# A change to a kernel

A Trainium2 kernel in raw Bass. Each change is traced through the code before it is run; then its result is given, and at the end why.

## The inputs

From the reference program:

~~~python
D_MODEL = 1024
BATCH = 1
SEQ = 256
DEPTH = 2
DEC_BATCH = 8
DEC_SEQ = 4
PAST_LEN = 2048
PAGE_SIZE = 128
D_MIX = D_MODEL
D_A = D_MIX // 4
D_B = D_MIX // 4
D_C = D_MIX // 4
D_D = D_MIX - D_A - D_B - D_C
CONV_A_W = 31
CONV_C_W = 3
CHUNK = 128
N_HEADS_B = 4
HD_B = D_B // N_HEADS_B
POOL_WINDOWS = (2, 4, 8, 16)
N_POOL_GROUPS = 4
POOL_GC = D_D // N_POOL_GROUPS
POOL_PAST = 15
D_IN = 2 * D_A + 2 * D_B + 3 * D_C + D_D
SPLIT_POINTS = (D_A, 2 * D_A, 2 * D_A + D_B, 2 * D_A + 2 * D_B, 2 * D_A + 2 * D_B + D_C,
                2 * D_A + 2 * D_B + 2 * D_C, 2 * D_A + 2 * D_B + 3 * D_C)
D_FF = (7 * D_MODEL) // 2
N_EXPERTS = 8
TOP_K = 2
MOE_BLOCK = 128
N_DENSE = (DEPTH + 1) // 2
N_MOE = DEPTH // 2
ALPHA = (2.0 * DEPTH) ** 0.25
BETA = (8.0 * DEPTH) ** -0.25
LN_EPS = 1e-5
kernel_name = "hymba_conv_gmlp_pool_deepnorm_decode"
~~~

The reference program's inputs, by name, type and shape:

~~~text
x_prompt: float32 [1, 256, 1024]
x_sample: float32 [8, 4, 1024]
state_conv_a: float32 [2, 8, 30, 256]
state_conv_c: float32 [2, 8, 2, 256]
state_pool_d: float32 [2, 8, 15, 256]
ln_in_g: float32 [1024]
ln_in_b: float32 [1024]
w_in: float32 [2, 1024, 2048]
conv_a_w: float32 [2, 31, 256]
conv_a_b: float32 [2, 256]
ln_a_g: float32 [2, 256]
ln_a_b: float32 [2, 256]
ln_v_g: float32 [2, 256]
ln_v_b: float32 [2, 256]
w_s: float32 [2, 4, 128, 128]
b_s: float32 [2, 4, 128]
conv_c_w: float32 [2, 3, 256]
w_pool: float32 [2, 4, 64, 64]
pool_scale: float32 [2, 256]
w_out: float32 [2, 1024, 1024]
ln_mix_g: float32 [2, 1024]
ln_mix_b: float32 [2, 1024]
w_ff_gate: float32 [1, 1024, 3584]
w_ff_up: float32 [1, 1024, 3584]
w_ff_down: float32 [1, 3584, 1024]
w_router: float32 [1, 1024, 8]
w_e_gate: float32 [1, 8, 1024, 3584]
w_e_up: float32 [1, 8, 1024, 3584]
w_e_down: float32 [1, 8, 3584, 1024]
ln_ffn_g: float32 [2, 1024]
ln_ffn_b: float32 [2, 1024]
~~~

## The kernel

This version passes the check below. Parts that the changes do not touch are left out, as marked.

~~~python
from contextlib import ExitStack
import numpy as np
import concourse.bass as bass
from concourse import mybir
ALU = mybir.AluOpType
ACT = mybir.ActivationFunctionType
AX_X = mybir.AxisListType.X
F32 = mybir.dt.float32
F32R = mybir.dt.float32r
I32 = mybir.dt.int32
P = 128
DEPTH, D_MODEL, SEQ, DEC_BATCH, DEC_SEQ = 2, 1024, 256, 8, 4
N_SAMPLE = DEC_BATCH * DEC_SEQ
TOKENS = SEQ + N_SAMPLE
KB = D_MODEL // P
MB = 2
# ... lines 17 to 19 left out
D_FF, N_EXPERTS = 3584, 8
# ... lines 21 to 23 left out
TT = 3
# ... lines 25 to 36 left out
MAX_EXTRA = 2 * TOKENS // (W + 1)
# ... lines 38 to 47 left out
VEC_ALL = 2 * KB + DEPTH * VEC_LAYER
# ... lines 49 to 51 left out
CST_ALL = sum(n for _, n in CST)
# ... lines 53 to 59 left out
def vec_at(name, layer=None):
# ... lines 61 to 75 left out
def build(nc, t_in, t_out):
    ctx = ExitStack()
    with ctx:
# ... lines 79 to 98 left out
        vec = sb("vec", [P, VEC_ALL])
        cst = sb("cst", [P, CST_ALL])
# ... lines 101 to 104 left out
        ws_s = sb("ws_s", [N_SAMPLE, DEPTH, HEADS, N_SAMPLE])
        bs = sb("bs", [P, DEPTH, MB, TOKENS])
        w_pool = sb("w_pool", [P, DEPTH, MB, P])
# ... lines 108 to 113 left out
        bank = [ctx.enter_context(nc.psum_tensor(f"bank{i}", [P, 512], F32)) for i in range(8)]
# ... lines 115 to 133 left out
        v_tok, at = part(work, at, TT, MB * P)
        assert at <= FB * TOKENS
        dd = sig
# ... lines 137 to 168 left out
        def const(name, dims=None):
            a, n = cst_at(name)
            v = cst[:, a:a + n]
            return v.rearrange("p (a b) -> p a b", a=dims) if dims else v
        ident = const("ident")
        before = const("before")
        ring_in = [sem(f"ring_in{i}") for i in range(SLOTS)]
        x_in, vec_in, cst_in, par_in = sem("x_in"), sem("vec_in"), sem("cst_in"), sem("par_in")
        past_a, past_c, past_d = sem("past_a"), sem("past_c"), sem("past_d")
        ones_ready, setup = sem("ones_ready"), sem("setup")
# ... lines 179 to 182 left out
        z_ready, z_act, z_dve = sem("z_ready"), sem("z_act"), sem("z_dve")
        conv_a, conv_c, gated_c = sem("conv_a"), sem("conv_c"), sem("gated_c")
        v_turned, v_tok_dve, v_tok_act = sem("v_turned"), sem("v_tok_dve"), sem("v_tok_act")
        mixed_b, b_sum, y_b = sem("mixed_b"), sem("b_sum"), sem("y_b")
        pool_step, mapped_d, y_d = sem("pool_step"), sem("mapped_d"), sem("y_d")
# ... lines 188 to 221 left out
        for layer in range(DEPTH):
            for j, c in enumerate(Z_CHUNKS):
                stream.append((in_chunk(t_in["w_in"][layer], c), z_ready, 16 * layer + FPC * (j + 1)))
            for j in range(KB // FPC):
                stream.append((in_chunk(t_in["w_out"][layer], j), proj_ready, KB * proj_uses + FPC * (j + 1)))
            proj_uses += 1
            if layer == 0:
                for g in range(GROUPS):
                    stream.append((in_chunk(t_in["w_ff_gate"][0], g), gate_ready, FPC * (g + 1)))
                    stream.append((in_chunk(t_in["w_ff_up"][0], g), up_ready, FPC * (g + 1)))
                for g in range(GROUPS):
                    done = (down_chunk, FPC * (g + 1)) if g < GROUPS - 1 else (proj_ready, 8 * proj_uses + 8)
                    stream.append((down_rows(t_in["w_ff_down"][0], g), *done))
# ... lines 235 to 248 left out
            c = START + p
            eng.wait_ge(ring_in[c % SLOTS], i * (16 * CPI // SLOTS) + 16 * (c // SLOTS + 1))
        def slot_of(c):
            return ring[c % SLOTS][:, :].rearrange("p (k n) -> p k n", n=FPC * P)
        def down_of(c):
            return ring[c % SLOTS][:, :].rearrange("p (k n) -> p k n", n=D_MODEL)
        def before_split(p):
            return [(kind, g) for g in range(E_GROUPS) for kind, at in (
                ("silu", item_place["up", g, 1] + 2),
                ("act", item_place["up", g, 1] + 3),
                ("parts", item_place["gate", g + 1, 1] + 3 if g + 1 < E_GROUPS else CPI),
            ) if min(at, CPI) == p]
        CUT_AHEAD = 2
        def in_cuts(stage):
            return KB * ["in", "y0", "mix0", "ffn0", "y1"].index(stage)
        Y_ORDER = [6, 7, 4, 5, 2, 3, 0, 1]
        block = ctx.enter_context(nc.Block())
        @block.sync
        def _(sp):
# ... lines 268 to 273 stand in the diff
                slot = down_of(c) if src.shape[2] == D_MODEL else slot_of(c)
                sp.dma_start(slot, src).then_inc(ring_in[c % SLOTS], 16)
            names = {"gate": "w_e_gate", "up": "w_e_up", "down": "w_e_down"}
            def load_item(i, expert):
                for p, (kind, g, half) in enumerate(item_chunks):
                    c = START + p
                    sp.wait_ge(lo_done, i * CPI + (c - SLOTS + 1))
                    w = t_in[names[kind]][0]
                    if kind == "down":
                        rows = GC // 2
                        at = g * GC + half * rows
                        src = w[bass.ds(expert, 1), at:at + rows, :]
                        slot = down_of(c)
                    else:
                        rows = D_MODEL // 2
                        src = w[bass.ds(expert, 1), half * rows:(half + 1) * rows, g * GC:(g + 1) * GC]
                        slot = ring[c % SLOTS][:, :].rearrange("p (k n) -> p k n", n=GC)
                    src = src.rearrange("e (k p) n -> p (e k) n", p=P)
                    sp.dma_start(slot, src).then_inc(ring_in[c % SLOTS], 16)
            with sp.Fori(0, N_EXPERTS) as i:
                load_item(i, i)
            sp.wait_ge(table_ready, 1)
            n_items = sp.value_load(table[0:1, 0:1], min_val=N_EXPERTS, max_val=N_EXPERTS + MAX_EXTRA)
            with sp.If(n_items > N_EXPERTS):
                with sp.Fori(N_EXPERTS, n_items) as i:
                    expert = sp.value_load(table[0:1, bass.ds(i - (N_EXPERTS - 1), 1)],
                                           min_val=0, max_val=N_EXPERTS - 1)
                    load_item(i, expert)
            y_out = t_out["y_t"].rearrange("(k p) t -> p k t", p=P)
            for half in range(2):
                sp.wait_ge(ln_out, LN_AT["ffn1"] + 4 * (half + 1))
                sp.dma_start(y_out[:, 4 * half:4 * half + 4, :], h[:, 4 * half:4 * half + 4, :]).then_inc(st_y, 16)
            sp.wait_ge(st_y, 32)
        @block.tensor
        def _(pe):
            mm = nc.tensor.matmul
            def ln_sums(name, x, sq, weights, ready):
                n, nb = LNS.index(name), LN_BLOCKS[name]
                for b in range(nb):
                    ready(b)
                    last = mm(bank[6][:, 0:TOKENS], weights[:, :], x[:, b, :], start=(b == 0), stop=(b == nb - 1))
                last.then_inc(ln_mean, 1)
                yield
                for b in range(nb):
                    pe.wait_ge(ln_sq, LN_AT[name] + b + 1)
                    last = mm(bank[7][:, 0:TOKENS], weights[:, :], sq[:, b, :], start=(b == 0), stop=(b == nb - 1))
# ... lines 320 to 325 stand in the diff
                              ident[0:rows, 0:rows], start=True, stop=True)
                last.then_inc(ln_spread, 1)
                yield
            def large_ln(name, ready):
                for _ in ln_sums(name, r if name != "in" else h, sq_l, ones_model, ready):
                    pass
            def w_parts(out, c, at, hi, lo, first, last):
                w1, w2 = w_hi[c % SPLIT][:, at:at + P], w_lo[c % SPLIT][:, at:at + P]
                for n, (w, x) in enumerate(((w1, hi), (w1, lo), (w2, hi))):
                    ins = mm(out, w, x, start=(first and n == 0), stop=(last and n == 2), skip_group_check=True)
                return ins
            def z_block(layer, n, c0):
                if n % FPC == 0:
                    pe.wait_ge(lo_done, c0 + n // FPC + 1)
                if n >= 6:
                    if n - 6 in Z_BY_ACT:
                        pe.wait_ge(z_act, len(Z_BY_ACT) * layer + Z_BY_ACT.index(n - 6) + 1)
                    else:
# ... lines 344 to 348 left out
                    last = w_parts(bank[n % 6][:, 0:TOKENS], c0 + n // FPC, k * FPC * P + at, x_hi[:, k, :],
                                   x_lo[:, k, :], k == 0, k == KB - 1)
                last.then_inc(z_ready, 1)
            def mixer(layer, c0):
                name_v, name_a = f"v{layer}", f"a{layer}"
                ln_v = ln_sums(name_v, gv, sq_s, ones_mix,
                               lambda b: pe.wait_ge(z_act, 10 * layer + 3 + b))
                ln_a = ln_sums(name_a, acc_a, sq_s, ones_mix,
                               lambda b: (pe.wait_ge(conv_a, MB * TAPS_A * (layer + 1)),
                                          pe.wait_ge(summed_s, 2 * MB * (layer + 1))))
                for n in range(8):
                    z_block(layer, n, c0)
                next(ln_v)
                for n in range(8, 11):
                    z_block(layer, n, c0)
                next(ln_v)
                for n in range(11, 13):
                    z_block(layer, n, c0)
# ... lines 367 to 377 stand in the diff
                        last = nc.tensor.transpose(bank[6][:, t * 256 + b * P:t * 256 + (b + 1) * P],
                                                   vn[:, b, t * P:(t + 1) * P], ident)
                last.then_inc(v_turned, 1)
# ... lines 381 to 386 stand in the diff
                for b in range(MB):
                    for half in range(2):
                        head, lo = 2 * b + half, 64 * half
                        for t in range(2):
                            mm(bank[b][lo:lo + 64, t * P:(t + 1) * P], v_tok[:, t, head * 64:head * 64 + 64],
                               ws_t[:, layer, head, :], start=True, stop=True)
# ... lines 393 to 398 stand in the diff
                for d in range(KB):
                    if d % FPC == 0:
                        pe.wait_ge(lo_done, c1 + d // FPC + 1)
                    for j, k in enumerate(Y_ORDER):
                        if d == 0:
                            pe.wait_ge(in_lo_done, in_cuts(f"y{layer}") + j + 1)
                        if d == 0 and j == 0:
                            pe.wait_ge(ln_xn, LN_AT[name_a] + MB)
                        last = w_parts(bank[(6 + d) % 8][:, 0:TOKENS], c1 + d // FPC, k * FPC * P + d % FPC * P,
                                       x_hi[:, k, :], x_lo[:, k, :], j == 0, j == KB - 1)
                    last.then_inc(proj_ready, 1)
                return c1 + KB // FPC
            def dense(c0):
                for g in range(GROUPS):
                    for which, ready in ((0, gate_ready), (1, up_ready)):
                        c = c0 + 2 * g + which
                        pe.wait_ge(lo_done, c + 1)
                        for f in range(FPC * g, FPC * (g + 1)):
# ... lines 417 to 422 left out
                                               k * FPC * P + f % FPC * P, x_hi[:, k, :], x_lo[:, k, :],
                                               k == 0, k == KB - 1)
                            last.then_inc(ready, 1)
                c0 += 2 * GROUPS
                pe.wait_ge(act_done, FB)
                for f in range(FB):
                    c = c0 + f // FPC
                    if f % FPC == 0:
                        pe.wait_ge(lo_done, c + 1)
                    pe.wait_ge(act_lo_done, f + 1)
                    at = f % 2 * TOKENS
                    for d in range(KB):
                        last = w_parts(bank[(6 + d) % 8][:, 0:TOKENS], c, f % FPC * D_MODEL + d * P,
                                       ad_hi[:, at:at + TOKENS], ad_lo[:, at:at + TOKENS], f == 0, f == FB - 1)
                        if f == FB - 1:
                            last.then_inc(proj_ready, 1)
                    if f < FB - 1:
                        last.then_inc(down_chunk, 1)
# ... lines 441 to 451 stand in the diff
            large_ln("ffn0", lambda b: pe.wait_ge(r_ready, KB + b + 1))
            c = mixer(1, c)
            large_ln("mix1", lambda b: pe.wait_ge(r_ready, 2 * KB + b + 1))
            pe.wait_ge(ln_out, LN_AT["mix1"] + KB)
            for t in range(TT):
                rows = TILE_ROWS[t]
                for k in range(KB):
                    last = mm(bank[0][0:rows, t * 8:t * 8 + 8], h[:, k, t * P:t * P + rows], w_router[:, k, :],
                              start=(k == 0), stop=(k == KB - 1))
            last.then_inc(logits_ready, 1)
            for t in range(TT):
                rows = TILE_ROWS[t]
                for half in range(2):
                    for k in range(4):
                        last = nc.tensor.transpose(bank[2 + 2 * t + half][0:rows, k * P:(k + 1) * P],
                                                   h[:, 4 * half + k, t * P:t * P + rows], ident)
                    last.then_inc(h_turned, 1)
            pe.wait_ge(chosen_ready, 1)
            for t in range(TT):
                for s in range(t + 1):
                    mm(bank[1][:, t * 8:t * 8 + 8], (before if s == t else ones)[:, :], chosen[:, s, :],
                       start=(s == 0), stop=(s == t))
            for s in range(TT):
                last = mm(bank[1][:, 24:32], ones[:, :], chosen[:, s, :], start=(s == 0), stop=(s == TT - 1))
            last.then_inc(pos_ready, 1)
            def gather(n):
                pe.wait_ge(sel_ready, n + 1)
                for k in range(KB):
                    for t in range(TT):
                        rows = TILE_ROWS[t]
                        last = mm(bank[2 + k // 4][:, k % 4 * W:(k % 4 + 1) * W],
# ... lines 483 to 486 left out
            def parts(out, hi, lo, w_at, columns, first, last):
                slot = w_at % SPLIT
                for n, (x, w) in enumerate(((hi, w_hi), (hi, w_lo), (lo, w_hi))):
                    ins = mm(out, x, w[slot][:, columns], start=(first and n == 0), stop=(last and n == 2),
# ... lines 491 to 497 left out
            n_items = pe.value_load(table[0:1, 0:1], min_val=N_EXPERTS, max_val=N_EXPERTS + MAX_EXTRA)
            with pe.Fori(0, n_items) as i:
# ... lines 500 to 550 left out
                for d in range(KB):
# ... lines 552 to 557 left out
                    mm(bank[[2, 3, 6, 7][d % 4]][:, 0:TOKENS], y_tok[:, d * P:(d + 1) * P], scat[:, :],
                       start=True, stop=True).then_inc(scattered, 1)
            pe.wait_ge(added, n_items * KB + KB)
            large_ln("ffn1", lambda b: None)
        @block.scalar
        def _(act):
            A = nc.scalar.activation
            def v_at(name, layer, b):
                a = vec_at(name, layer) + b
                return vec[:, a:a + 1]
            def ln_squares(name, x, sq):
                for b in range(LN_BLOCKS[name]):
                    act.wait_ge(ln_xc, LN_AT[name] + b + 1)
                    A(sq[:, b, :], x[:, b, :], ACT.Square).then_inc(ln_sq, 1)
            def ln_gain(name, x, out, g, bias, func=ACT.Identity):
                for b in range(LN_BLOCKS[name]):
                    act.wait_ge(ln_xn, LN_AT[name] + b + 1)
                    A(out[:, b, :], x[:, b, :], func, scale=vec[:, g + b:g + b + 1],
                      bias=vec[:, bias + b:bias + b + 1]).then_inc(ln_out, 1)
            def z_out(layer, n, func, *outs):
                act.wait_ge(z_ready, 16 * layer + n + 1)
                b = bank[n % 6]
                if len(outs) == 1:
                    last = A(outs[0], b[:, 0:TOKENS], func)
                else:
                    A(outs[0], b[:, 0:SEQ], func)
                    last = A(outs[1], sample_cols(b), func)
                last.then_inc(z_act, 1)
            def cut(c):
# ... lines 587 to 592 left out
                A(w_hi[c % SPLIT][:, :], ring[c % SLOTS][:, :], ACT.Copy).then_inc(hi_done, 1)
            def cut_rows(x, ks):
                for k in ks:
                    A(x_hi[:, k, :], x[:, k, :], ACT.Copy).then_inc(in_hi_done, 1)
            def mixer(layer, c0):
                for b in range(MB):
                    z_out(layer, b, ACT.Sigmoid, sig[:, b, :])
                cut(c0 + 3)
                cut(c0 + 4)
                for b in range(MB):
                    z_out(layer, 4 + b, ACT.Gelu, gv[:, b, :])
                cut(c0 + 5)
                for b in range(MB):
                    z_out(layer, 6 + b, ACT.Gelu, gu[:, b, :])
                cut(c0 + 6)
                if layer:
                    act.wait_ge(pool_step, 8)
                    act.wait_ge(st_d, 64)
                for b in range(MB):
                    z_out(layer, 8 + b, ACT.Copy, prompt_of(ext_d, b, POOL_PAST),
                          samples_of(ext_d, b, POOL_PAST, POOL_PAST, POOL_PAST + DEC_SEQ))
                cut(c0 + 7)
                ln_squares(f"v{layer}", gv, sq_s)
                for b in range(MB):
                    z_out(layer, 10 + b, ACT.Copy, cc[:, b, :])
                cut(c0 + 8)
                ln_gain(f"v{layer}", gv, vn, vec_at("ln_v_g", layer), vec_at("ln_v_b", layer))
                cut(c0 + 9)
                cut(c0 + 10)
                act.wait_ge(summed_s, 2 * MB * (layer + 1))
                for b in range(MB):
                    act.wait_ge(mapped_d, 2 * layer + b + 1)
                    A(y[:, 6 + b, :], bank[4 + b][:, 0:TOKENS], ACT.Copy,
                      scale=v_at("pool_scale", layer, b)).then_inc(y_d, 1)
                act.wait_ge(v_turned, 2 * layer + 2)
                A(v_tok[0:N_SAMPLE, 2, :], bank[7][0:N_SAMPLE, 0:MB * P], ACT.Copy).then_inc(v_tok_act, 1)
                act.wait_ge(y_d, 2 * (layer + 1))
                cut_rows(y, [6, 7])
                ln_squares(f"a{layer}", acc_a, sq_s)
                act.wait_ge(z_dve, len(Z_BY_DVE) * (layer + 1))
                cut_rows(y, [4, 5])
                act.wait_ge(y_b, 2 * (layer + 1))
                cut_rows(y, [2, 3])
                ln_gain(f"a{layer}", acc_a, y, vec_at("ln_a_g", layer), vec_at("ln_a_b", layer), ACT.Silu)
                act.wait_ge(ln_out, LN_AT[f"a{layer}"] + MB)
                cut_rows(y, [0, 1])
                for c in range(c0 + 11, c0 + 15):
                    if c < START + CUT_AHEAD:
                        cut(c)
            def large_ln(name, g, bias, cut_after=False):
                x = h if name == "in" else r
                ln_squares(name, x, sq_l)
                if name == "in":
                    cut(0)
                    cut(1)
                for b in range(KB):
                    act.wait_ge(ln_xn, LN_AT[name] + b + 1)
                    A(h[:, b, :], x[:, b, :], ACT.Identity, scale=vec[:, g + b:g + b + 1],
                      bias=vec[:, bias + b:bias + b + 1]).then_inc(ln_out, 1)
# ... lines 652 to 657 left out
            act.wait_ge(vec_in, 16)
# ... lines 659 to 662 left out
            for g in range(GROUPS):
                for f in range(FPC * g, FPC * (g + 1)):
# ... lines 665 to 667 left out
                    A(gate_d[:, f % 2, :], bank[2 * (f % 3)][:, 0:TOKENS], ACT.Silu).then_inc(silu_done, 1)
                cut(DENSE_AT + 2 * g + 3)
                cut(DENSE_AT + 2 * g + 4)
            for g in range(GROUPS):
                for f in range(FPC * g, FPC * (g + 1)):
# ... lines 673 to 675 left out
                    A(ad_hi[:, f % 2 * TOKENS:(f % 2 + 1) * TOKENS], act_d[:, f, :], ACT.Copy).then_inc(act_hi_done, 1)
# ... lines 677 to 683 left out
            for t in range(TT):
                rows = TILE_ROWS[t]
                act.wait_ge(h_turned, 2 * t + 2)
                A(h_tok[0:rows, t, 512:1024], bank[3 + 2 * t][0:rows, :], ACT.Copy).then_inc(h_tok_act, 1)
            act.wait_ge(route, 5)
            A(col[:, 2, :], col[:, 2, :], ACT.Exp).then_inc(exp_done, 1)
            def tokens_hi(n):
                for half in range(2):
                    act.wait_ge(gathered, n * 2 + half + 1)
                    A(x_hi[:, 4 * half:4 * half + 4, 0:W], bank[2 + half][:, :].rearrange("p (k n) -> p k n", k=4),
                      ACT.Copy).then_inc(x_hi_done, 1)
            tokens_hi(0)
            act.wait_ge(table_ready, 1)
            n_items = act.value_load(table[0:1, 0:1], min_val=N_EXPERTS, max_val=N_EXPERTS + MAX_EXTRA)
            with act.Fori(0, n_items) as i:
                for p in range(CPI + 1):
                    for kind, g in before_split(p):
                        if kind == "silu":
# ... lines 702 to 704 left out
                            A(gate_e[:, g % 2, :], bank[2 * (g % 2)][:, :], ACT.Silu).then_inc(e_silu, 1)
                        if kind == "parts":
                            act.wait_ge(a_turned, i * E_GROUPS + g + 1)
                            A(a_hi, bank[6][:, :].rearrange("p (f n) -> p f n", f=GB),
                              ACT.Copy).then_inc(a_hi_done, 1)
                        if kind == "act" and g == 0:
                            act.wait_ge(sel_turned, i + 1)
                            A(scat[:, :], bank[7][:, 0:TOKENS], ACT.Copy).then_inc(scat_ready, 1)
                    if CUT_AHEAD <= p < CPI:
                        item_arrived(act, i, p)
                        act.wait_ge(chunk_done, i * CPI + p + 1)
                        A(w_hi[(START + p) % SPLIT][:, :], ring[(START + p) % SLOTS][:, :], ACT.Copy).then_inc(hi_done, 1)
                tokens_hi(i + 1)
                with act.If(i < n_items - 1):
                    for p in range(CUT_AHEAD):
                        item_arrived(act, i + 1, p)
                        act.wait_ge(chunk_done, i * CPI + CPI + p + 1)
                        A(w_hi[(START + p) % SPLIT][:, :], ring[(START + p) % SLOTS][:, :], ACT.Copy).then_inc(hi_done, 1)
                act.wait_ge(chunk_done, i * CPI + SPLIT + CPI)
                A(y_tok[:, 512:1024], bank[5][:, :], ACT.Copy).then_inc(yt_act, 1)
            large_ln("ffn1", vec_at("ln_ffn_g", 1), vec_at("ln_ffn_b", 1))
        @block.vector
        def _(dve):
            V = nc.vector
            def v_at(name, layer, b):
                a = vec_at(name, layer) + b
                return vec[:, a:a + 1]
# ... lines 732 to 747 left out
                n = LNS.index(name)
                dve.wait_ge(ln_var, n + 1)
                for t in range(TT):
                    rows = TILE_ROWS[t]
                    last = V.tensor_tensor_reduce(out=diag[0:rows, t, 0:rows], in0=bank[7][0:rows, t * P:t * P + rows],
                                                  in1=ident[0:rows, 0:rows], scale=1.0, scalar=LN_EPS, op0=ALU.mult,
                                                  op1=ALU.add, accum_out=var_tok[0:rows, t:t + 1])
                last.then_inc(ln_ve, 1)
            def ln_scale(name, x):
                dve.wait_ge(ln_spread, LNS.index(name) + 1)
                for b in range(LN_BLOCKS[name]):
                    V.tensor_tensor(x[:, b, :], x[:, b, :], bank[7][:, 0:TOKENS], ALU.mult).then_inc(ln_xn, 1)
            def residual(use, cuts={}):
                for d in range(KB):
                    dve.wait_ge(proj_ready, KB * use + d + 1)
                    V.scalar_tensor_tensor(out=r[:, d, :], in0=h[:, d, :], scalar=ALPHA,
                                           in1=bank[(6 + d) % 8][:, 0:TOKENS], op0=ALU.mult,
                                           op1=ALU.add).then_inc(r_ready, 1)
# ... lines 766 to 772 stand in the diff
                    n = 2 + b
                    dve.wait_ge(z_ready, 16 * layer + n + 1)
                    dve.wait_ge(z_act, 10 * layer + b + 1)
                    V.tensor_tensor(prompt_of(ext_a, b, PAST_A), bank[n % 6][:, 0:SEQ], sig[:, b, 0:SEQ], ALU.mult)
                    V.tensor_tensor(samples_of(ext_a, b, PAST_A, PAST_A, PAST_A + DEC_SEQ),
                                    sample_cols(bank[n % 6]), sample_cols(sig[:, b, :]),
                                    ALU.mult).then_inc(z_dve, 1)
                cut(c0 + 3)
                cut(c0 + 4)
                def gated():
                    dve.wait_ge(past_c, 64 * (layer + 1))
                    if layer:
                        dve.wait_ge(st_c, 64)
                    for b in range(MB):
                        n = 12 + b
                        dve.wait_ge(z_ready, 16 * layer + n + 1)
                        dve.wait_ge(z_act, 10 * layer + 9 + b)
                        V.tensor_tensor(prompt_of(ext_c, b, PAST_C), bank[n % 6][:, 0:SEQ], cc[:, b, 0:SEQ], ALU.mult)
                        V.tensor_tensor(samples_of(ext_c, b, PAST_C, PAST_C, PAST_C + DEC_SEQ),
# ... lines 792 to 821 left out
                dve.wait_ge(v_turned, 2 * layer + 1)
                V.tensor_copy(v_tok[:, 0:2, :], bank[6][:, :].rearrange("p (t n) -> p t n", t=2)).then_inc(v_tok_dve, 1)
                n_out = LEN_C - PAST_C
                for tap in range(TAPS_C):
                    for b in range(MB):
                        w = v_at("conv_c_w", layer, tap * MB + b)
                        src, out = ext_c[:, b, tap:tap + n_out], acc_c[:, b, 0:n_out]
                        if tap == 0:
                            dve.wait_ge(z_dve, 6 * layer + 3 + b)
                            V.tensor_scalar(out, src, w, None, ALU.mult).then_inc(conv_c, 1)
                        else:
                            dve.wait_ge(conv_c, 6 * layer + 2 * (tap - 1) + b + 1)
                            V.scalar_tensor_tensor(out=out, in0=src, scalar=w, in1=out, op0=ALU.mult,
                                                   op1=ALU.add).then_inc(conv_c, 1)
                for b in range(MB):
                    n = 14 + b
                    dve.wait_ge(z_ready, 16 * layer + n + 1)
                    dve.wait_ge(conv_c, 6 * layer + 5 + b)
                    V.tensor_tensor(y[:, 4 + b, 0:SEQ], bank[n % 6][:, 0:SEQ], acc_c[:, b, 0:SEQ], ALU.mult)
                    rows = acc_c[:, b, SEQ + PAST_C:LEN_C].rearrange("p (s l) -> p s l", s=DEC_BATCH)[:, :, 0:DEC_SEQ]
# ... lines 842 to 847 stand in the diff
                    dve.wait_ge(b_sum, 2 * layer + b + 1)
                    V.tensor_tensor(y[:, 2 + b, :], cc[:, b, :], gu[:, b, :], ALU.mult).then_inc(y_b, 1)
                cut(c0 + 10)
                ln_centre(f"a{layer}", acc_a)
                ln_variance(f"a{layer}")
                for j in range(2, 6):
                    cut_one(y, f"y{layer}", j, Y_ORDER[j])
                ln_scale(f"a{layer}", acc_a)
                for j in range(6, 8):
                    cut_one(y, f"y{layer}", j, Y_ORDER[j])
            V.memset(ones_model[:, :], 1.0 / D_MODEL)
            V.memset(minus_half[:, :], -0.5)
            V.memset(var_tok[:, :], 1.0)
            V.memset(ones_mix[:, :], 1.0 / (MB * P))
            V.memset(ones[:, :], 1.0).then_inc(ones_ready, 1)
            V.memset(ext_a[:, :, 0:PAST_A], 0.0)
            V.memset(ext_c[:, :, 0:PAST_C], 0.0)
            V.memset(ext_d[:, :, 0:POOL_PAST], 0.0)
            V.memset(sum_a[:, :, 0:1], 0.0).then_inc(ones_ready, 1)
            ln_centre("in", h)
            dve.wait_ge(cst_in, 16)
            cut(0)
            cut(1)
            ln_variance("in")
# ... lines 872 to 878 stand in the diff
            ln_centre("mix0", r)
            cut(DENSE_AT + 2)
            ln_variance("mix0")
            ln_scale("mix0", r)
            cut_rows(h, "mix0", range(KB))
            dve.wait_ge(st_v, 64)
            for g in range(GROUPS):
                for f in range(FPC * g, FPC * (g + 1)):
                    dve.wait_ge(silu_done, f + 1)
                    dve.wait_ge(up_ready, f + 1)
                    V.tensor_tensor(act_d[:, f, :], gate_d[:, f % 2, :], bank[2 * (f % 3) + 1][:, 0:TOKENS],
                                    ALU.mult).then_inc(act_done, 1)
                    cut(DENSE_AT + 3 + f)
            for g in range(GROUPS):
                for f in range(FPC * g, FPC * (g + 1)):
                    dve.wait_ge(act_hi_done, f + 1)
                    at = f % 2 * TOKENS
                    V.tensor_tensor(ad_lo[:, at:at + TOKENS], act_d[:, f, :], ad_hi[:, at:at + TOKENS].bitcast(F32),
# ... lines 897 to 923 left out
            V.tensor_copy(logit[0:N_SAMPLE, 2, :], bank[0][0:N_SAMPLE, 16:24]).then_inc(route, 1)
# ... lines 925 to 1011 left out
            n_items = dve.value_load(table[0:1, 0:1], min_val=N_EXPERTS, max_val=N_EXPERTS + MAX_EXTRA)
            with dve.Fori(0, n_items) as i:
                for t in range(TT):
                    rows = TILE_ROWS[t]
                    last = V.tensor_scalar(sel_w[0:rows, t, :], const("slot")[0:rows, :],
                                           item_pos[0:rows, t, bass.ds(i, 1)], item_gate[0:rows, t, bass.ds(i, 1)],
                                           ALU.is_equal, ALU.mult)
                last.then_inc(sel_w_ready, 1)
                for p in range(CPI + 1):
                    for kind, g in before_split(p):
                        if kind == "act":
                            dve.wait_ge(e_silu, i * E_GROUPS + g + 1)
                            dve.wait_ge(chunk_done, i * CPI + SPLIT + item_place["up", g, 1] + 1)
                            V.tensor_tensor(gate_e[:, g % 2, :], gate_e[:, g % 2, :], bank[2 * (g % 2) + 1][:, :],
                                            ALU.mult).then_inc(e_act, 1)
                            if g == 3:
                                select(sel, bass.ds(i + 1, 1), sel_ready)
                        if kind == "parts":
                            dve.wait_ge(a_hi_done, i * E_GROUPS + g + 1)
                            V.tensor_tensor(a_lo, bank[6][:, :].rearrange("p (f n) -> p f n", f=GB),
                                            a_hi.bitcast(F32), ALU.subtract).then_inc(a_lo_done, 1)
                    if CUT_AHEAD <= p < CPI:
                        dve.wait_ge(hi_done, i * CPI + START + p + 1)
# ... lines 1035 to 1047 stand in the diff
                                    ALU.add).then_inc(added, 1)
            ln_centre("ffn1", r)
            ln_variance("ffn1")
            ln_scale("ffn1", r)
# ... lines 1052 to 1059 stand in the diff
                G.dma_start(ws_s[:, layer, :, :], t_in["ws_s"][layer].rearrange("h j i -> j h i")).then_inc(par_in, 16)
                G.dma_start(bs[:, layer, :, :], t_in["bs_t"][layer].rearrange("(k p) t -> p k t", p=P)).then_inc(par_in, 16)
            G.dma_start(w_router[:, :, :], t_in["w_router"][0].rearrange("(k p) e -> p k e", p=P)).then_inc(par_in, 16)
            pool.wait_ge(pool_set, 1)
            for layer in range(DEPTH):
                for half in range(2):
                    lo = 64 * half
                    G.dma_start(w_pool[lo:lo + 64, layer, :, lo:lo + 64],
                                t_in["w_pool"][layer].rearrange("(b two) c d -> two c b d", two=2)[half]).then_inc(par_in, 16)
            def load_past(layer):
                for ext, past, src, done in ((ext_a, PAST_A, "past_a", past_a), (ext_c, PAST_C, "past_c", past_c),
                                             (ext_d, POOL_PAST, "past_d", past_d)):
                    for b in range(MB):
                        v = samples_of(ext, b, past, 0, past)
                        s = t_in[src][layer, b * P:(b + 1) * P]
                        for half in range(2):
                            lo = 4 * half
                            G.dma_start(v[:, lo:lo + 4, :], s[:, lo:lo + 4, :]).then_inc(done, 16)
            load_past(0)
            pool.wait_ge(par_in, PARAMS * 16)
            for layer in range(DEPTH):
                G.affine_select(out=ws_t[:, layer, :, :], in_=ws_t[:, layer, :, :], compare_op=ALU.is_ge, fill=0.0,
                                base=0, pattern=[[0, HEADS], [1, CHUNK]], channel_multiplier=-1)
            w4 = ws_s[:, :, :, :].rearrange("p l h i -> p (l h) i")
            G.affine_select(out=w4, in_=w4, compare_op=ALU.is_ge, fill=0.0, base=0,
                            pattern=[[0, DEPTH * HEADS], [1, N_SAMPLE]], channel_multiplier=-1).then_inc(pool_set, 1)
            pool.wait_ge(pool_set, 2)
            w5 = ws_s[:, :, :, :].rearrange("p l h (s i) -> p (l h) s i", s=DEC_BATCH)
            G.affine_select(out=w5, in_=w5, compare_op=ALU.is_ge, fill=0.0, base=0,
                            pattern=[[0, DEPTH * HEADS], [-DEC_SEQ, DEC_BATCH], [0, DEC_SEQ]],
                            channel_multiplier=1).then_inc(setup, 1)
            def layer_norm_root(name):
                n = LNS.index(name)
                pool.wait_ge(ln_ve, n + 1)
                G.tensor_tensor(rstd_tok[:, :], var_tok[:, :], minus_half[:, :], ALU.pow).then_inc(ln_rs, 1)
            def pooling(layer):
                base = 8 * layer
                pool.wait_ge(past_d, 64 * (layer + 1))
                pool.wait_ge(z_act, 10 * layer + 8)
                n = LEN_D
                def add(dst, src, p0, b0, shift, lo):
                    return G.tensor_tensor(dst[p0:P, b0:MB, lo:n], src[p0:P, b0:MB, lo:n],
                                           src[p0:P, b0:MB, lo - shift:n - shift], ALU.add)
# ... lines 1103 to 1108 stand in the diff
                add(sum_b, sum_a, 64, 1, 8, 15).then_inc(pool_step, 1)
                pool.wait_ge(pool_step, base + 4)
                inv = const("inv_count", MB)
                for lo, s in ((0, sum_a), (64, sum_b)):
                    hi = lo + 64
                    G.tensor_tensor(dd[lo:hi, :, 0:SEQ], s[lo:hi, :, POOL_PAST:POOL_PAST + SEQ],
                                    inv[lo:hi, :, 0:SEQ], ALU.mult)
                    for b in range(MB):
                        last = G.tensor_tensor(sample_cols(dd[:, b, :])[lo:hi],
                                               samples_of(s, b, POOL_PAST, POOL_PAST, POOL_PAST + DEC_SEQ)[lo:hi],
                                               sample_cols(inv[:, b, :])[lo:hi], ALU.mult)
                    last.then_inc(pool_step, 1)
                pool.wait_ge(pool_step, base + 6)
                G.tensor_tensor(dd[:, :, 0:SEQ], dd[:, :, 0:SEQ], ext_d[:, :, POOL_PAST:POOL_PAST + SEQ],
                                ALU.subtract).then_inc(pool_step, 1)
                for b in range(MB):
                    last = G.tensor_tensor(sample_cols(dd[:, b, :]), sample_cols(dd[:, b, :]),
                                           samples_of(ext_d, b, POOL_PAST, POOL_PAST, POOL_PAST + DEC_SEQ), ALU.subtract)
                last.then_inc(pool_step, 1)
            def store_rows(layer, ext, past, name, done):
                for b in range(MB):
                    G.dma_start(t_out[name + "_p"][layer, b * P:(b + 1) * P], ext[:, b, SEQ:SEQ + past]).then_inc(done, 16)
                    G.dma_start(t_out[name + "_s"][layer, b * P:(b + 1) * P],
                                samples_of(ext, b, past, DEC_SEQ, DEC_SEQ + past)).then_inc(done, 16)
            layer_norm_root("in")
# ... lines 1134 to 1139 stand in the diff
                    taps = vec[:, at + b:at + b + MB * (TAPS_A - 1) + 1:MB]
                    for l in range(DEC_SEQ):
                        last = G.tensor_tensor(prod_s[b][:, :, l, :], samples_of(ext_a, b, PAST_A, l, l + TAPS_A),
# ... lines 1143 to 1152 stand in the diff
                for b in range(MB):
                    G.dma_start(t_out["v_p"][layer, b * P:(b + 1) * P], vn[:, b, SEQ - CHUNK:SEQ]).then_inc(st_v, 16)
                    G.dma_start(t_out["v_s"][layer, b * P:(b + 1) * P], vn[:, b, SEQ:TOKENS]).then_inc(st_v, 16)
                if layer + 1 < DEPTH:
                    pool.wait_ge(z_dve, 6 * layer + 6)
                    for s in (st_a, st_c, st_d):
                        pool.wait_ge(s, 64 * (layer + 1))
                    load_past(layer + 1)
                layer_norm_root(f"mix{layer}")
                layer_norm_root(f"ffn{layer}")
            for s in (st_a, st_c, st_d, st_v):
                pool.wait_ge(s, 64 * DEPTH)
PARAMS = 3 * DEPTH + 1 + 2 * DEPTH
_OUTS = {"y_t": (D_MODEL, TOKENS), "conv_a_p": (DEPTH, MB * P, PAST_A), "conv_a_s": (DEPTH, MB * P, DEC_BATCH, PAST_A),
         "conv_c_p": (DEPTH, MB * P, PAST_C), "conv_c_s": (DEPTH, MB * P, DEC_BATCH, PAST_C),
         "pool_d_p": (DEPTH, MB * P, POOL_PAST), "pool_d_s": (DEPTH, MB * P, DEC_BATCH, POOL_PAST),
         "v_p": (DEPTH, MB * P, CHUNK), "v_s": (DEPTH, MB * P, N_SAMPLE)}
def constants():
# ... lines 1171 to 1174 left out
    pos = np.concatenate([np.arange(SEQ), np.full(N_SAMPLE, SEQ)])
# ... lines 1176 to 1184 left out
def kernel(**inputs):
# ... lines 1186 to 1188 left out
    arrays = {"cst": constants()}
    rows = np.concatenate([x["x_prompt"].reshape(SEQ, D_MODEL), x["x_sample"].reshape(N_SAMPLE, D_MODEL)])
    arrays["x_t"] = rows.T
    vecs = [x["ln_in_g"].reshape(-1, P), x["ln_in_b"].reshape(-1, P)]
    for layer in range(DEPTH):
        vecs += [x[name][layer].reshape(-1, P) for name, _ in VEC]
    arrays["vec"] = np.concatenate(vecs).T
    for name, src in (("past_a", "state_conv_a"), ("past_c", "state_conv_c"), ("past_d", "state_pool_d")):
# ... lines 1197 to 1201 left out
    for name in ("w_in", "w_out", "w_pool", "w_router", "w_ff_gate", "w_ff_up", "w_ff_down", "w_e_gate", "w_e_up", "w_e_down"):
# ... lines 1203 to 1205 left out
    t_in = {k[3:]: nc.dram_tensor(k, v.shape, F32, kind="ExternalInput").ap() for k, v in arrays.items()}
    t_out = {k: nc.dram_tensor(f"out_{k}", s, F32, kind="ExternalOutput").ap() for k, s in _OUTS.items()}
    build(nc, t_in, t_out)
# ... lines 1209 to 1220 left out
~~~

## The check

Each version is built for the chip and then run in the instruction-level simulator with its race detector on. The run must end, and the outputs must be finite and agree with the reference within bounds. A version can fail by a data race, a semaphore race, a deadlock, NaN or inf, wrong values, a read of memory that it has not written, or a refusal by the build. The simulator fills memory that was never written with NaN and refuses most reads of bytes that still belong to an earlier tile. The race detector takes semaphore waits and drains, with what follows from them, as order. Queue order serves between TensorE's matmuls and transposes, except in the row-tile case below; on another engine it does not order a compute instruction's write after an earlier compute instruction's read, whatever the distance. It also counts as data races, when nothing orders them, two engines on one PSUM bank and 32-partition quadrant, reads included; two matmuls from different row tiles of one tiling mode into one bank and quadrant; and two Pool instructions in which different Q7 cores both read or both write the same 16 partitions, the cores being counted from each operand's start partition. A wait on an engine's compute instruction covers its earlier compute instructions. Most reads of SBUF or PSUM bytes last written under another tensor's name are refused, padding included.

## Change 1, to the kernel above

~~~diff
--- before.py
+++ after.py
@@ -268,6 +268,8 @@
             xt = t_in["x_t"].rearrange("(k p) t -> p k t", p=P)
             for half in range(2):
                 sp.dma_start(h[:, 4 * half:4 * half + 4, :], xt[:, 4 * half:4 * half + 4, :]).then_inc(x_in, 16)
+            sp.dma_start(vec[:, :], t_in["vec"]).then_inc(vec_in, 16)
+            sp.dma_start(cst[:, :], t_in["cst"]).then_inc(cst_in, 16)
             for c, (src, _, _) in enumerate(stream):
                 if c >= SLOTS:
                     sp.wait_ge(lo_done, c - SLOTS + 1)
@@ -320,6 +322,8 @@
                 last.then_inc(ln_var, 1)
                 yield
                 pe.wait_ge(ln_rs, n + 1)
+                if name == "in":
+                    pe.wait_ge(cst_in, 16)
                 for t in range(TT):
                     rows = TILE_ROWS[t]
                     last = mm(bank[7][:, t * P:t * P + rows], rstd_tok[0:rows, t:t + 1].broadcast_to([rows, P]),
@@ -367,11 +371,6 @@
                 next(ln_v)
                 for n in range(13, 16):
                     z_block(layer, n, c0)
-                for b in range(MB):
-                    pe.wait_ge(pool_step, 8 * (layer + 1))
-                    pe.wait_ge(z_act, 10 * (layer + 1))
-                    mm(bank[4 + b][:, 0:TOKENS], w_pool[:, layer, b, :], dd[:, b, :],
-                       start=True, stop=True).then_inc(mapped_d, 1)
                 pe.wait_ge(ln_out, LN_AT[name_v] + MB)
                 for t in range(2):
                     for b in range(MB):
@@ -381,6 +380,8 @@
                 for b in range(MB):
                     last = nc.tensor.transpose(bank[7][0:N_SAMPLE, b * P:(b + 1) * P], vn[:, b, SEQ:TOKENS], ident)
                 last.then_inc(v_turned, 1)
+                pe.wait_ge(setup, 1)
+                pe.wait_ge(par_in, PARAMS * 16)
                 pe.wait_ge(v_tok_dve, layer + 1)
                 pe.wait_ge(v_tok_act, layer + 1)
                 pe.wait_ge(z_dve, len(Z_BY_DVE) * layer + 4)
@@ -393,6 +394,11 @@
                         last = mm(bank[b][lo:lo + 64, SEQ:TOKENS], v_tok[0:N_SAMPLE, 2, head * 64:head * 64 + 64],
                                   ws_s[:, layer, head, :], start=True, stop=True)
                     last.then_inc(mixed_b, 1)
+                for b in range(MB):
+                    pe.wait_ge(pool_step, 8 * (layer + 1))
+                    pe.wait_ge(z_act, 10 * (layer + 1))
+                    mm(bank[4 + b][:, 0:TOKENS], w_pool[:, layer, b, :], dd[:, b, :],
+                       start=True, stop=True).then_inc(mapped_d, 1)
                 for _ in ln_a:
                     pass
                 c1 = c0 + len(Z_CHUNKS)
@@ -441,11 +447,7 @@
                 return c0 + GROUPS
             pe.wait_ge(ones_ready, 1)
             pe.wait_ge(x_in, 32)
-            pe.wait_ge(cst_in, 16)
             large_ln("in", lambda b: None)
-            pe.wait_ge(setup, 1)
-            pe.wait_ge(par_in, PARAMS * 16)
-            pe.wait_ge(cst_in, 16)
             c = mixer(0, 0)
             large_ln("mix0", lambda b: pe.wait_ge(r_ready, b + 1))
             c = dense(c)
@@ -766,7 +768,6 @@
                     if d in cuts:
                         cut(cuts[d])
             def mixer(layer, c0):
-                dve.wait_ge(past_a, 64 * (layer + 1))
                 if layer:
                     dve.wait_ge(st_a, 64)
                 for b in range(MB):
@@ -842,6 +843,7 @@
                     V.tensor_tensor(sample_cols(y[:, 4 + b, :]), sample_cols(bank[n % 6]), rows,
                                     ALU.mult).then_inc(z_dve, 1)
                 cut_rows(y, f"y{layer}", Y_ORDER[:2])
+                dve.wait_ge(par_in, PARAMS * 16)
                 for b in range(MB):
                     dve.wait_ge(mixed_b, 2 * layer + b + 1)
                     V.tensor_tensor(cc[:, b, :], bank[b][:, 0:TOKENS], bs[:, layer, b, :], ALU.add).then_inc(b_sum, 1)
@@ -872,7 +874,7 @@
             ln_scale("in", h)
             cut_rows(h, "in", range(KB))
             cut(2)
-            dve.wait_ge(par_in, PARAMS * 16)
+            dve.wait_ge(vec_in, 16)
             mixer(0, 0)
             n = len(Z_CHUNKS)
             residual(0, {1: n + 3, 3: DENSE_AT, 5: DENSE_AT + 1})
@@ -1035,13 +1037,15 @@
                         V.tensor_tensor(w_lo[(START + p) % SPLIT][:, :], ring[(START + p) % SLOTS][:, :],
                                         w_hi[(START + p) % SPLIT][:, :].bitcast(F32), ALU.subtract).then_inc(lo_done, 1)
                 tokens_lo(i + 1)
-                with dve.If(i < n_items - 1):
-                    for p in range(CUT_AHEAD):
+                def cut_next(p):
+                    with dve.If(i < n_items - 1):
                         dve.wait_ge(hi_done, i * CPI + CPI + START + p + 1)
                         V.tensor_tensor(w_lo[(START + p) % SPLIT][:, :], ring[(START + p) % SLOTS][:, :],
                                         w_hi[(START + p) % SPLIT][:, :].bitcast(F32), ALU.subtract).then_inc(lo_done, 1)
+                cut_next(0)
                 dve.wait_ge(chunk_done, i * CPI + SPLIT + CPI)
                 V.tensor_copy(y_tok[:, 0:512], bank[4][:, :]).then_inc(yt_dve, 1)
+                cut_next(1)
                 for d in range(KB):
                     dve.wait_ge(scattered, i * KB + d + 1)
                     V.tensor_tensor(r[:, d, :], r[:, d, :], bank[[2, 3, 6, 7][d % 4]][:, 0:TOKENS],
@@ -1052,8 +1056,6 @@
         @block.gpsimd
         def _(pool):
             G = nc.gpsimd
-            G.dma_start(vec[:, :], t_in["vec"]).then_inc(vec_in, 16)
-            G.dma_start(cst[:, :], t_in["cst"]).then_inc(cst_in, 16)
             G.memset(w_pool[:, :, :, :], 0.0).then_inc(pool_set, 1)
             for layer in range(DEPTH):
                 G.dma_start(ws_t[:, layer, :, :], t_in["ws_t"][layer].rearrange("h j i -> j h i")).then_inc(par_in, 16)
@@ -1103,6 +1105,7 @@
                 add(sum_a, ext_d, 0, 0, 1, 1).then_inc(pool_step, 1)
                 pool.wait_ge(pool_step, base + 1)
                 add(sum_b, sum_a, 0, 0, 2, 3).then_inc(pool_step, 1)
+                layer_norm_root(f"v{layer}")
                 pool.wait_ge(pool_step, base + 2)
                 add(sum_a, sum_b, 0, 1, 4, 7).then_inc(pool_step, 1)
                 pool.wait_ge(pool_step, base + 3)
@@ -1134,6 +1137,7 @@
             pool.wait_ge(cst_in, 16)
             pool.wait_ge(ones_ready, 2)
             for layer in range(DEPTH):
+                pool.wait_ge(past_a, 64 * (layer + 1))
                 pool.wait_ge(z_dve, 6 * layer + 2)
                 at = vec_at("conv_a_w", layer)
                 for b in range(MB):
@@ -1143,10 +1147,9 @@
                                                taps.unsqueeze(1).broadcast_to([P, DEC_BATCH, TAPS_A]), ALU.mult)
                     last.then_inc(prods, 1)
                 pooling(layer)
+                layer_norm_root(f"a{layer}")
                 store_rows(layer, ext_a, PAST_A, "conv_a", st_a)
                 store_rows(layer, ext_d, POOL_PAST, "pool_d", st_d)
-                layer_norm_root(f"v{layer}")
-                layer_norm_root(f"a{layer}")
                 pool.wait_ge(z_dve, 6 * layer + 4)
                 store_rows(layer, ext_c, PAST_C, "conv_c", st_c)
                 pool.wait_ge(ln_out, LN_AT[f"v{layer}"] + MB)
~~~

### Trace

1. The hunks, in order.
- SP: loads `vec` and `cst` after the two `h` loads (`vec_in`, `cst_in`).
- PE `ln_sums`: waits `cst_in` for `"in"` before the spread matmuls into bank 7.
- PE mixer: removes the two `w_pool` matmuls (banks 4 and 5, `mapped_d`) that preceded the v transposes.
- PE mixer: adds waits on `setup` and `par_in` before the mixing matmuls.
- PE mixer: puts the `w_pool` matmuls after the mixing loop.
- PE start: drops the waits on `cst_in`, `setup` and `par_in`.
- DVE mixer: drops `past_a`; adds `par_in` before `bs` is read.
- DVE start: `vec_in` replaces `par_in`.
- DVE expert loop: splits one `If` into `cut_next(0)` and `cut_next(1)` around the `y_tok` copy.
- Pool: drops the `vec` and `cst` loads; moves the `v` root into `pooling` and the `a` root before the stores; adds a `past_a` wait.

2. SP loads. Destinations and sources keep the same partition-first shape, and SP may issue a plain copy. Each semaphore gets one increment of 16, and each wait is for 16. The Trainium skill's DMA page says the full 16 means all the data has landed. The streamed chunks come behind these loads on SP, and no wait stands between them.

3. Readers of `cst` and `vec`. DVE has `dve.wait_ge(cst_in, 16)` before `cut(0)` and `ln_variance("in")`, whose reduction takes `ident`. PE first takes `ident` in the spread matmuls, behind the new wait. Does Pool read `taps` from `vec` with no `vec_in` wait? Pool waits `z_dve` at 6*0 + 2 = 2. Those increments are DVE's, in the mixer after its new `vec_in` wait, so the landing of `vec` is ordered through DVE. ACT has its own `act.wait_ge(vec_in, 16)`. These readers are covered.

4. The moved `w_pool` matmuls, banks first. Banks 4 and 5 last hold z blocks n = 10 and 11 (10 % 6 = 4, 11 % 6 = 5), which ACT reads as `z_act` 9 and 10. The waits `z_act` 10*(layer+1) and `pool_step` 8*(layer+1) travelled with the matmuls. `w_pool` is covered by `par_in`, which now stands earlier in the same PE mixer. The banks and operands are in order.

5. Who consumes `mapped_d`? ACT's mixer, which no hunk alters, reads at layer 0:
   - `act.wait_ge(summed_s, 2 * MB * (layer + 1))`, value 4;
   - `act.wait_ge(mapped_d, 2 * layer + b + 1)`, value 1 for b = 0 and 2 for b = 1, each followed by the write of `y[:, 6 + b, :]`;
   - only then `act.wait_ge(v_turned, 2 * layer + 2)`, value 2, and the copy `A(v_tok[0:N_SAMPLE, 2, :], ...)` with `.then_inc(v_tok_act, 1)`.
   So `v_tok_act` becomes 1 only after `mapped_d` has reached 2.

6. What does PE need before it raises `mapped_d`? In the new order at layer 0, after z block 15, PE waits `ln_out`, transposes into bank 6 (`v_turned` = 1) and into bank 7 (`v_turned` = 2). It then waits `setup`, `par_in`, `v_tok_dve` 1 and `pe.wait_ge(v_tok_act, layer + 1)`, value 1. The mixing matmuls follow, and the two `w_pool` matmuls with `.then_inc(mapped_d, 1)` come after those. So `mapped_d` leaves 0 only after `v_tok_act` is 1.

7. Could another path raise either count? The only printed increment of `v_tok_act` is ACT's copy, and the only printed increment of `mapped_d` is PE's matmul in `mixer`. Both start at 0 and this is the first trip, so no earlier layer's surplus can meet them. The ACT mixer is printed in full, so the wait on `mapped_d` before the copy is not a matter of a hidden line. PE's wait is in its own stream, ahead of the matmuls. The skill's PSUM page has TensorE matmuls start and complete in program order, and its tensor page limits the reorder to pulling LDWEIGHTS ahead, so the later matmul cannot overtake the wait. In the old order PE gave `mapped_d` 1 and 2 before the transposes, which let ACT go on; the move removed that. ACT holds at `mapped_d >= 1` and PE at `v_tok_act >= 1`: a cycle of two.

8. Does something stop the run before that point? The moved Pool roots are the main candidates. Inside `pooling`, the `v` root waits `ln_ve` for `v0`, which comes from DVE's variance of `v0`. PE runs `ln_v` amid its z blocks, and ACT squares `gv` before its hold, so that chain does not use `mapped_d`. DVE's placement of it lies in lines left out (792 to 821) and is not settled here. Were it to stall, the outcome would also be a hang. The `a` root waits on DVE work after `mixed_b`, which now sits behind PE's hold; Pool's layer 0 stores therefore also stay unissued, which adds waiters to the cycle.

9. Dropped `past_a` on DVE. The printed DVE writes go to `ext_a` at prompt columns and at sample columns from PAST_A on, while the loads write sample columns 0 to PAST_A. These are disjoint. The sample history is read in Pool's product, behind the new wait of 64*(layer+1). The prompt convolution's lines are left out. No conflict shows.

10. `bs` is read by DVE behind `dve.wait_ge(par_in, PARAMS * 16)`, and `ws_t` and `ws_s` by PE behind both moved waits. Both are closed.

11. Expert loop. `cut_next(0)` and `cut_next(1)` keep the `lo_done` order of p = 0, then 1, with the `y_tok` copy between. PE's lines there are partly left out, and the loop lies beyond the layer 0 hold, so it is not met first.

12. Forecast. The cycle of steps 5 to 7 rests on printed waits alone, is independent of timing and arrives in layer 0. No data race was found ahead of it. The run is expected to stop with ACT waiting for `mapped_d` and PE waiting for `v_tok_act`.

Verdict before the run: it deadlocks (chance of passing: 2 in 100).

### Result

The version deadlocked.

~~~text
DeadlockException: Deadlock detected!
simulate(): machine quiescent with 20 timeline(s) still parked — deadlock:
  core 0 I-1244: parked on SemWait { wait: SyncWait { sync_type: semaphore, id: 133, ant_name: Some("v_tok_act"), wait_mode: sem_ge_imm, wait_value: Some(1), wait_reg: None }, receive_overhead_ns: 12 }
  core 0 I-5421: parked on SemWait { wait: SyncWait { sync_type: semaphore, id: 138, ant_name: Some("mapped_d"), wait_mode: sem_ge_imm, wait_value: Some(1), wait_reg: None }, receive_overhead_ns: 8 }
  core 0 I-6587: parked on SemWait { wait: SyncWait { sync_type: semaphore, id: 165, ant_name: Some("in_hi_done"), wait_mode: sem_ge_imm, wait_value: Some(9), wait_reg: None }, receive_overhead_ns: 7 }
[cut]
~~~

## Trying a fix

Steps 5 to 7 found this: I-1244 is PE on `v_tok_act` 1, I-5421 is ACT on `mapped_d` 1; I-6587, on `in_hi_done` 9, follows. The message is cut. ACT must copy `v_tok` before waiting for `mapped_d`; reordering ACT keeps the later pool matmuls.

~~~diff
--- before.py
+++ after.py
@@ -623,10 +623,10 @@
                 cut(c0 + 10)
                 act.wait_ge(summed_s, 2 * MB * (layer + 1))
+                act.wait_ge(v_turned, 2 * layer + 2)
+                A(v_tok[0:N_SAMPLE, 2, :], bank[7][0:N_SAMPLE, 0:MB * P], ACT.Copy).then_inc(v_tok_act, 1)
                 for b in range(MB):
                     act.wait_ge(mapped_d, 2 * layer + b + 1)
                     A(y[:, 6 + b, :], bank[4 + b][:, 0:TOKENS], ACT.Copy,
                       scale=v_at("pool_scale", layer, b)).then_inc(y_d, 1)
-                act.wait_ge(v_turned, 2 * layer + 2)
-                A(v_tok[0:N_SAMPLE, 2, :], bank[7][0:N_SAMPLE, 0:MB * P], ACT.Copy).then_inc(v_tok_act, 1)
                 act.wait_ge(y_d, 2 * (layer + 1))
                 cut_rows(y, [6, 7])
~~~

PE raises `v_turned` before it waits for `v_tok_act`, so ACT can copy, PE can mix and then raise `mapped_d`, in both layers, with every count unchanged. The copy stays behind `summed_s` but no longer follows `pool_step` 8 through `mapped_d`; bytes of `work` shared with `v_tok` would then race. Sequential `part` calls make that unlikely. The left-out DVE lines around the earlier `v` root remain the other risk. Chance of passing: 85 in 100.

The patched version passed the check.

The pass confirms that raising `v_tok_act` before the `mapped_d` loop removes the hold, and the check found no second fault behind it; the patched version was not run on a chip. This cures the fault, adds no wait and gives up no hunk. Putting the `w_pool` matmuls just before PE's `v_tok_act` wait would also break this cycle (not run), but takes back part of the move. The remark on `part` calls above guesses at left-out lines.

## Why change 1 failed

The rule comes from the code: each engine meets the waits of its stream in order, so an increment placed after a wait cannot help to satisfy that wait. Before the change PE raised `mapped_d` ahead of the v transposes, with no `v_tok_act` wait in front of it in that layer. A chip would hang too (not run), since each engine's increment stands behind its own wait for the other's; the Trainium skill's page on debugging hangs lists an unsatisfiable set of semaphore waits as a usual cause.

The trace in hindsight. The forecast was right, by the true cause. Steps 5 to 7 decided it, and they hold.

Step 8 left the place of DVE's `v0` variance to lines 792 to 821, which are left out. The parked waits show that the run got as far as the PE and ACT hold, and PE reaches it only after `ln_out` for `v0`, so the moved `v` root did not stall layer 0. Steps 9 and 11 rested partly on left-out lines; the patched version keeps those hunks and met no fault there in the simulator, though no run tested them alone.

To carry over. When an increment is moved later in one engine's stream, list the waits it now stands behind, and check on the engine that consumes it whether the increments for those waits come, directly or through other engines, after the consuming wait.
